# A change to a kernel

A Trainium2 kernel in Tile. Each change is traced through the code before it is run; then its result is given, and at the end why.

## The inputs

From the reference program:

~~~python
D_MODEL = 1024
BATCH = 1
SEQ = 1024
DEPTH = 1
MLA_HEADS = 8
QK_NOPE = 64
QK_ROPE = 32
V_HEAD = 64
Q_LORA = 256
KV_LORA = 128
ROPE_THETA = 10000.0
Q_BLOCK = 128
MLA_WIDTH = MLA_HEADS * V_HEAD
RWKV_HEADS = 8
RWKV_HEAD = 64
RWKV_WIDTH = RWKV_HEADS * RWKV_HEAD
DECAY_LORA = 64
A_LORA = 64
GATE_LORA = 128
GN_EPS = 64e-5
N_BRANCHES = 2
MIX_WIDTH = MLA_WIDTH + RWKV_WIDTH
FFN_HIDDEN = 2816
CONV_WIDTH = 3
NORM_EPS = 1e-6
MLA_COLS = Q_LORA + KV_LORA + QK_ROPE
RWKV_COLS = 3 * RWKV_WIDTH + A_LORA + 2 * DECAY_LORA + 2 * GATE_LORA
GATE_COLS = N_BRANCHES * D_MODEL
IN_COLS = MLA_COLS + RWKV_COLS + GATE_COLS
kernel_name = "hybrid_mla_rwkv7_gated_encoder"
~~~

The reference program's inputs, by name, type and shape:

~~~text
x: float32 [1, 1024, 1024]
positions: int32 [1, 1024]
norm_mix_g: float32 [1, 1024]
w_in: float32 [1, 1024, 4448]
b_gate: float32 [1, 2, 1024]
q_a_norm_g: float32 [1, 256]
kv_a_norm_g: float32 [1, 128]
w_uq: float32 [1, 256, 768]
w_ukv: float32 [1, 128, 1024]
qn_norm_g: float32 [1, 64]
qr_norm_g: float32 [1, 32]
kn_norm_g: float32 [1, 64]
kr_norm_g: float32 [1, 32]
shift_mu: float32 [1, 2, 1984]
w0: float32 [1, 2, 512]
w2: float32 [1, 2, 64, 512]
a0: float32 [1, 512]
a2: float32 [1, 64, 512]
g2: float32 [1, 2, 128, 512]
k_k: float32 [1, 512]
k_a: float32 [1, 512]
r_k: float32 [1, 8, 64]
ln_x_g: float32 [1, 512]
ln_x_b: float32 [1, 512]
w_o: float32 [1, 1024, 1024]
w_merge: float32 [1, 1024, 1024]
norm_ffn_g: float32 [1, 1024]
w_ffn_gate: float32 [1, 1024, 2816]
w_ffn_up: float32 [1, 1024, 2816]
ffn_conv_w: float32 [1, 3, 2816]
ffn_conv_b: float32 [1, 2816]
w_ffn_down: float32 [1, 2816, 1024]
~~~

## The kernel

This version passes the check below. Parts that the changes do not touch are left out, as marked.

~~~python
import math
from contextlib import ExitStack
import numpy as np
import concourse.bass as bass
import concourse.tile as tile
from concourse import mybir
from concourse._compat import with_exitstack
F32 = mybir.dt.float32
R = mybir.dt.float32r
I32 = mybir.dt.int32
AF = mybir.ActivationFunctionType
ALU = mybir.AluOpType
AX_X = mybir.AxisListType.X
PSUM = bass.MemoryType.PSUM
DRAM = bass.MemoryType.DRAM
D = 1024
T = 1024
FFN = 2816
NF = FFN // 128
NCH = 16
C = 64
NPAIR = 4
# ... lines 23 to 29 stand in the diff
C_GNE = 388
C_KKB = 389
C_ONE = 390
C_B64 = NCST = 391
NCONST = 519
KK_SHIFT = 22
SC_BUFS = 2
XORDER = (("w", 0, 0), ("x", 0), ("w", 1, 0), ("x", 1), ("w", 2, 0), *(("x", k) for k in range(2, 8)),
          ("m", 0, 0), ("m", 1, 0), ("m", 2, 0), ("m", 0, 1), ("m", 1, 1), ("m", 2, 1),
          *(("m", t, k) for k in (2, 3) for t in range(3)),
          ("w", 0, 1), ("w", 1, 1), ("w", 2, 1), *(("q", k) for k in range(8)), ("r",),
          *(("m", 0, k) for k in range(4, 8)), *(("m", 1, k) for k in range(4, 8)), ("s",), *(("m", 2, k) for k in range(4, 8)))
HS_BUFS = 7
LAG = 3
LATENCY = {
    "a0": 4000, "a1": 5000, "a2": 4000, "a3": 4000, "nm": 2100, "nz": 7020, "inv": 32000, "u": 10000, "y": 2125, "t": 2500,
    "b0": 5600, "b1": 0, "b2": 3720, "er": 2400, "ak": 2160, "sb": 4900, "bt": 1500, "hop": 1000, "gn": 4500, "last": 1500,
# ... lines 47 to 57 left out
GB = 2
HB = 2
# ... lines 60 to 64 left out
VSPEC = (
    ("gmix", 8), ("bgate", 16), ("mp", 16), ("mn", 16), ("gqa", 2), ("gkva", 1), ("gqn", 1), ("gkn", 1),
    ("gq1", 1), ("gq2", 1), ("gkr", 1), ("w0f", 4), ("w0b", 4), ("a0", 4), ("kk", 4), ("ka", 4), ("rk", 4),
    ("lng", 4), ("lnb", 4), ("gffn", 8), ("cw0", NF), ("cw1", NF), ("cw2", NF), ("cb", NF),
# ... lines 69 to 78 left out
def block_kernel(ctx: ExitStack, tc: tile.TileContext, a):
    nc = tc.nc
    V, S, G = nc.vector, nc.scalar, nc.gpsimd
    mult, add, sub = ALU.mult, ALU.add, ALU.subtract
    H = (slice(0, 64), slice(64, 128))
    NOSYNC = mybir.DependencyInfo(mybir.DependencyClass.NoSync, mybir.DependencyReason.DATA)
    def pool(name, bufs=1, side="left", space=bass.MemoryType.SB):
        return tc.tile_pool(name=name, bufs=bufs, side=side, space=space, reuse_waits="tile")
    def psum(name, bufs=1, side="left"):
        return tc.tile_pool(name=name, bufs=bufs, side=side, space=PSUM, reuse_waits="tile")
    cp = ctx.enter_context(pool("cp"))
    dr = ctx.enter_context(tc.tile_pool(name="dr", bufs=1, space=DRAM))
    SETS = {AF.Exp: "natural_log_exp_and_others", AF.Ln: "natural_log_exp_and_others", AF.Sigmoid: "sigmoid_and_others",
            AF.Tanh: "sigmoid_and_others", AF.Sin: "trig_and_small", AF.Silu: "silu_and_others"}
    cur = {"set": None, "load": None, "group": []}
    def act(out, in_, func, **kw):
        name = SETS.get(func)
        if name is None:
            return S.activation(out, in_, func, **kw)
        if name != cur["set"]:
            ld = S.preload_act_table_set(name)
            for g in cur["group"]:
                tc.add_manual_dep(ld.ins, g.ins.name, NOSYNC, reason="table set order")
            if cur["load"] is not None and not cur["group"]:
                tc.add_manual_dep(ld.ins, cur["load"].ins.name, NOSYNC, reason="table set order")
            cur.update(set=name, load=ld, group=[])
        i = S.activation(out, in_, func, **kw)
        tc.add_manual_dep(i.ins, cur["load"].ins.name, NOSYNC, reason="table set order")
        cur["group"].append(i)
        return i
    cst = cp.tile([128, NCST], F32, name="cst")
    nc.sync.dma_start(cst, a["consts"][:, 0:NCST])
    b64r = cp.tile([128, 128], R, name="b64r")
# ... lines 112 to 115 left out
    eps = cst[:, C_EPS:C_EPS + 1]
    gneps = cst[:, C_GNE:C_GNE + 1]
    kkb = cst[:, C_KKB:C_KKB + 1]
    def vc(name, i=0, rows=slice(0, 128)):
        o = VOFF[name] + i
        return vec[rows, o:o + 1]
    def dt(name, shape):
        return dr.tile(shape, F32, name=name)
    d_gate = [dt(f"d_gate{j}", [128, T]) for j in range(16)]
    d_gl = [dt(f"d_gl{d}", [128, T]) for d in range(2)]
    d_rw = {q: [dt(f"d_{q}{p}", [128, T]) for p in range(NPAIR)]
            for q in ("r", "v", "kk", "x1", "x2", "s0", "s1", "bo")}
    d_qh, d_ql = (dt(f"d_q{x}", [512, T]) for x in "hl")
    d_qrh, d_qrl = (dt(f"d_qr{x}", [128, 2, T]) for x in "hl")
    d_kh, d_kl = (dt(f"d_k{x}", [512, T]) for x in "hl")
    d_krh = dt("d_krh", [64, T])
    d_krl = dt("d_krl", [64, T])
    d_zero = dt("d_zero", [32, T])
    d_vh = dt("d_vh", [4, 128, 8, 128])
    d_vl = dt("d_vl", [4, 128, 8, 128])
    d_oa, d_ob = ([[dt(f"d_o{b}{x}{p}", [128, T]) for x in "hl"] for p in range(NPAIR)] for b in "ab")
    d_y0 = [dt(f"d_y0{j}", [128, T]) for j in range(8)]
    def halves(n=T):
        return [slice(i, i + 512) for i in range(0, n, 512)]
    def split(x, hi, lo, eng=None):
        S.copy(hi, x)
        (eng or G).tensor_tensor(out=lo, in0=x, in1=hi.bitcast(F32), op=sub)
    wpool = {}
    def wload(src, n, tag="w", bufs=None):
        wp = wpool[tag]
        raw = wp.tile([128, n], F32, tag=f"{tag}raw", name=f"{tag}raw")
        wpool["load"] = nc.sync.dma_start(raw, src)
        hi = wp.tile([128, n], R, tag=f"{tag}hi", name=f"{tag}hi", bufs=bufs)
        lo = wp.tile([128, n], R, tag=f"{tag}lo", name=f"{tag}lo", bufs=bufs)
        split(raw, hi, lo)
        return hi, lo
    def wcols(src, h):
        return wload(src[:, h * 512:(h + 1) * 512], 512, bufs=2)
    def mm3(ps, wh, wl, xs, first=True, last=True):
        n = len(xs)
        for k, (xh, xl) in enumerate(xs):
            ws = slice(k * 128, (k + 1) * 128)
            for hs in halves():
                nc.tensor.matmul(ps[:, hs], wh[:, ws], xh[:, hs], start=(first and k == 0), stop=False)
                nc.tensor.matmul(ps[:, hs], wh[:, ws], xl[:, hs], start=False, stop=False)
            for hs in halves():
                nc.tensor.matmul(ps[:, hs], wl[:, ws], xh[:, hs], start=False, stop=(last and k == n - 1))
    def mm32(ps, w, x, first=True, last=True):
        for hs in halves():
            nc.tensor.matmul(ps[:, hs], w, x[:, hs], start=first, stop=last)
    def rsqrt_(out, ss, scale, bias):
        act(out, ss, AF.Ln, scale=scale, bias=bias)
        act(out, out, AF.Exp, scale=-0.5)
    ctx.enter_context(tc.manual_schedule(engines={mybir.EngineType.PE}))
    sP = ExitStack()
    psA = sP.enter_context(psum("psA", 2, "right"))
    wpool["w"] = ctx.enter_context(pool("wpa", 2, side="right"))
    hp = ctx.enter_context(pool("hp", side="right"))
    def place(tag, name, dtype=R, shape=None):
        return hp.tile(shape or [128, T], dtype, tag=tag, name=name)
    hx = [(place(f"hh{k}", f"hh{k}"), place(f"hl{k}", f"hl{k}")) for k in range(8)]
    rstd = place("rstd", "rstd", F32)
    saL = ExitStack()
    psm = saL.enter_context(psum("psm", 2))
    ap_ = saL.enter_context(pool("ap"))
    cosT, sinT = (ap_.tile([128, T], F32, name=n) for n in ("cosT", "sinT"))
    cqh, cql = (ap_.tile([128, 2, T], R, name=n) for n in ("cqh", "cql"))
    ckh, ckl = (ap_.tile([128, T], R, name=n) for n in ("ckh", "ckl"))
    l1, l2 = (ap_.tile([128, T], F32, name=n) for n in ("l1", "l2"))
    a2w = ap_.tile([128, 512], F32, name="a2w")
    b16, onesr = (ap_.tile([128, 128], R, name=n) for n in ("b16", "onesr"))
    onef = ap_.tile([128, 128], F32, name="onef")
    G.memset(onef, 1.0)
    G.tensor_copy(onesr, onef)
    HT = (slice(0, 512), slice(512, 1024))
    nst = [0]
    def st1():
        return psA.tile([128, 512], F32, tag="st", name="st", bufs=3)
    def po1():
        return psA.tile([128, 512], F32, tag="po", name="po", bufs=1)
# ... lines 196 to 198 left out
    def up1():
        return psm.tile([128, 512], F32, tag="up", name="up")
    def ss1():
        return psm.tile([128, 512], F32, tag="ss", name="ss")
    def mmk(outs, wh, wl, x, first, last):
        xh, xl = x
        for o, hs in zip(outs, HT):
            nc.tensor.matmul(o, wh, xh[:, hs], start=first, stop=False)
            nc.tensor.matmul(o, wh, xl[:, hs], start=False, stop=False)
        for o, hs in zip(outs, HT):
            nc.tensor.matmul(o, wl, xh[:, hs], start=False, stop=last)
# ... lines 210 to 212 left out
    with pool("xp") as xp:
        xt = [xp.tile([128, T], F32, name=f"xt{k}") for k in range(8)]
        acc = xp.tile([128, T], F32, name="xacc")
        w3 = {}
        def wl3(t, h):
            raw = xp.tile([128, 512], F32, tag=f"raw{t}", name=f"raw{t}{h}")
            nc.sync.dma_start(raw, a["w_in"][t][:, h * 512:(h + 1) * 512])
            if h == 0:
                hi, lo = (xp.tile([128, 512], R, name=f"{n}{t}") for n in ("whi", "wlo"))
            else:
                hi, lo = (wpool["w"].tile([128, 512], R, tag=n, name=n, bufs=2) for n in ("whi", "wlo"))
            split(raw, hi, lo)
            w3[t, h] = hi, lo
        def ld(k):
            nc.sync.dma_start(xt[k], a["xT"][k * 128:(k + 1) * 128, :])
            hh, hl = hx[k]
            S.activation(hh, xt[k], AF.Copy, scale=vc("gmix", k))
            V.scalar_tensor_tensor(out=hl, in0=xt[k], scalar=vc("gmix", k), in1=hh.bitcast(F32), op0=mult, op1=sub)
        def square(k):
            if k == 0:
                S.activation(acc, xt[0], AF.Square)
            else:
                S.activation(xt[k], xt[k], AF.Square)
                G.tensor_tensor(out=acc, in0=acc, in1=xt[k], op=add)
        def mm(t, k):
            wh, wl = w3[t, k // 4]
            ws = slice(k % 4 * 128, (k % 4 + 1) * 128)
            mmk(first3[t], wh[:, ws], wl[:, ws], hx[k], k == 0, k == 7)
        def rotary_tables():
            posi = xp.tile([128, T], I32, name="posi")
            nc.sync.dma_start(posi, a["pos"].to_broadcast([128, T]))
# ... lines 244 to 247 left out
            for dst, off, fin in ((sinT, 0.0, 0.0), (cosT, 0.25, 0.5 * math.pi)):
                V.tensor_scalar(kq, ang, 1.0 / (2 * math.pi), off, op0=mult, op1=add)
                V.tensor_scalar(kq, kq, magic, -magic, op0=add, op1=add)
                src = ang
                rest = 2 * math.pi
                for bits in (8, 8, 8, 24):
# ... lines 254 to 260 left out
                    src = dst
# ... lines 262 to 268 left out
        for step in XORDER:
# ... lines 270 to 279 left out
            else:
                for hs in HT:
                    ss = ss1()
# ... lines 283 to 294 left out
        for x, hs in zip(ps, HT):
            V.tensor_tensor(out=q[:, hs], in0=x, in1=rstd[:, hs], op=mult)
    for q, ps in zip([*cqs, ckv], first3):
        evac(q, ps)
    nc.sync.dma_start(a2w, a["w_l1"])
    for dst, src in ((b64r, a["consts"][:, C_B64:]), (b16, a["b16"])):
# ... lines 301 to 304 left out
    om, on = VOFF["mp"], VOFF["mn"]
    V.tensor_tensor(out=c0, in0=vec[:, om:om + 16], in1=vec[:, on:on + 16], op=add)
# ... lines 307 to 313 left out
    def inproj(j, done):
        ps = big()
        for k in range(8):
            if k % 4 == 0:
                wh, wl = wcols(a["w_in"][j], k // 4)
            ws = slice(k % 4 * 128, (k % 4 + 1) * 128)
# ... lines 320 to 326 left out
        S.activation(out, u, AF.Identity, scale=c0[:, i:i + 1])
        V.scalar_tensor_tensor(out=out[:, 1:], in0=u[:, :-1], scalar=vc("mp", i), in1=out[:, 1:], op0=mult, op1=add)
        V.scalar_tensor_tensor(out=out[:, :-1], in0=u[:, 1:], scalar=vc("mn", i), in1=out[:, :-1], op0=mult, op1=add)
    def parted(x, hi=None, lo=None):
        if hi is None:
            hi, lo = t5("ghi", "ghi", GB, R), t5("glo", "glo", GB, R)
        S.copy(hi, x)
        G.tensor_tensor(out=lo, in0=x, in1=hi.bitcast(F32), op=sub)
        return hi, lo
    def parted2(x):
        hi, lo = tt("phi", dtype=R), tt("plo", dtype=R)
        return [parted(x[:, hs], hi[:, hs], lo[:, hs]) for hs in HT]
    def gsum(wts, parts):
        ss = ss1()
        for i, x in enumerate(parts):
            nc.tensor.matmul(ss, wts, x, start=(i == 0), stop=(i == 1))
        return ss
    now = [0.0]
    def mul(ps, w, x, **kw):
        now[0] += 213 if w.dtype == R else 853
        return nc.tensor.matmul(ps, w, x, **kw)
    def norm_cq():
        sq = [tt("sq") for _ in range(2)]
        for i in range(2):
            S.activation(sq[i], cqs[i], AF.Square)
        G.tensor_tensor(out=sq[0], in0=sq[0], in1=sq[1], op=add)
# ... lines 353 to 355 left out
        for x, hs in zip(pt, HT):
            rsqrt_(rs[:, hs], gsum(onesr, x), 1.0 / 256, eps)
        for i in range(2):
            V.scalar_tensor_tensor(out=cqs[i], in0=cqs[i], scalar=vc("gqa", i), in1=rs, op0=mult, op1=mult)
            split(cqs[i], cqh[:, i, :], cql[:, i, :], V)
        yield "cq"
    def norm_ckv():
        sq = tt("sq")
        S.activation(sq, ckv, AF.Square)
# ... lines 365 to 367 left out
        for x, hs in zip(pt, HT):
            rsqrt_(rs[:, hs], gsum(onesr, x), 1.0 / 128, eps)
        V.scalar_tensor_tensor(out=ckv, in0=ckv, scalar=vc("gkva"), in1=rs, op0=mult, op1=mult)
        split(ckv, ckh, ckl, V)
        yield "cq"
    def key_rope():
        kro = slice(64, 128)
        sq = tt("sqk")
        S.activation(sq[kro, :], l2[kro, :], AF.Square)
        yield "kr"
        rs = tt("rsk")
        for hs in HT:
            ss = ss1()
            mul(ss[kro], onef[kro, 0:64], sq[kro, hs], start=True, stop=True)
            rsqrt_(rs[kro, hs], ss[kro], 1.0 / 32, eps[kro])
        kr = tt("kr")
        V.scalar_tensor_tensor(out=kr[kro, :], in0=l2[kro, :], scalar=vc("gkr", 0, kro), in1=rs[kro, :], op0=mult, op1=mult)
        yield "kr2"
        A_, B_ = slice(64, 96), slice(96, 128)
        ka, kb = sq, rs
        V.tensor_tensor(out=ka[kro, :], in0=kr[kro, :], in1=cosT[kro, :], op=mult)
        V.scalar_tensor_tensor(out=kb[A_, :], in0=kr[B_, :], scalar=-1.0, in1=sinT[B_, :], op0=mult, op1=mult)
        V.tensor_tensor(out=kb[B_, :], in0=kr[A_, :], in1=sinT[A_, :], op=mult)
        V.tensor_tensor(out=ka[kro, :], in0=ka[kro, :], in1=kb[kro, :], op=add)
        for hs in HT:
            hi, lo = t5("hi", "hi", HB, R), t5("lo", "lo", HB, R)
            split(ka[kro, hs], hi[kro], lo[kro], V)
            for dst, src in ((d_krh, hi), (d_krl, lo)):
                for half in range(2):
                    nc.sync.dma_start(dst[half:32:2, hs], src[64 + 32 * half:80 + 32 * half, :].bitcast(F32))
        yield "kr3"
        z = tt("z")
        G.memset(z[0:64, :], 0.0)
        G.memset(z[32:33, :], 1.0)
        for dst, src in ((d_zero, z[0:32, :]), (d_krl[32:64, :], z[0:32, :]), (d_krh[32:64, :], z[32:64, :])):
            nc.sync.dma_start(dst, src)
        yield "kr3"
    def up(ps, wh, wl, xs, hs):
        n = len(xs)
        for k, (xh, xl) in enumerate(xs):
            ws = slice(k * 128, (k + 1) * 128)
            mul(ps, wh[:, ws], xh[:, hs], start=(k == 0), stop=False)
            mul(ps, wh[:, ws], xl[:, hs], start=False, stop=False)
            mul(ps, wl[:, ws], xh[:, hs], start=False, stop=(k == n - 1))
    cqx = [(cqh[:, i, :], cql[:, i, :]) for i in range(2)]
    ckx = [(ckh, ckl)]
    def t5(n, tag="hs", bufs=HS_BUFS, dtype=F32):
        return tt(n, tag, bufs, dtype, w=512)
    def lift(ps):
        q, sq = t5("q"), t5("sqh")
        S.activation(sq, ps, AF.Square)
        V.tensor_copy(q, ps)
        return q, sq
    def hnorm(sq, parts, wts, n, qs, gains):
        rsqrt_(sq, gsum(wts, parts), 1.0 / n, eps)
        for q, g in zip(qs, gains):
            V.scalar_tensor_tensor(out=q, in0=q, scalar=g, in1=sq, op0=mult, op1=mult)
    def mla_nope(j, isq):
        xs, src, g = ((cqx, "w_uq", gqs[:, 0:1]), (ckx, "w_uk", vc("gkn")))[0 if isq else 1]
        wh, wl = wload(a[src][j], 128 * len(xs), "s")
        for hs in HT:
            ps = up1()
            up(ps, wh, wl, xs, hs)
# ... lines 431 to 434 left out
            hi, lo = t5("hi", "hi", HB, R), t5("lo", "lo", HB, R)
            split(q, hi, lo, V)
            for qd, kd, x in ((d_qh, d_kh, hi), (d_ql, d_kl, lo)):
                nc.sync.dma_start((qd if isq else kd)[j * 128:(j + 1) * 128, hs], x.bitcast(F32))
            yield "nope2"
    def mla_rope():
        ws = [wload(a["w_uq"][4 + i], 256, "s") for i in range(2)]
        for hs in HT:
            two = []
            for i in range(2):
                ps = up1()
                up(ps, *ws[i], cqx, hs)
                two.append(lift(ps))
                yield "rope"
            (q1, s1), (q2, s2) = two
            G.tensor_tensor(out=s1, in0=s1, in1=s2, op=add)
            pt = parted(s1)
            yield "rope2"
            hnorm(s1, pt, b16, 32.0, [q1, q2], [gqs[:, 1:2], gqs[:, 2:3]])
            for half, op in enumerate((sub, add)):
                hi, lo = t5("hi", "hi", HB, R), t5("lo", "lo", HB, R)
                t, o = t5("t", "ht", 2), t5("o", "ht", 2)
                V.tensor_tensor(out=o, in0=two[half][0], in1=cosT[:, hs], op=mult)
                G.tensor_tensor(out=t, in0=two[1 - half][0], in1=sinT[:, hs], op=mult)
                V.tensor_tensor(out=o, in0=o, in1=t, op=op)
                split(o, hi, lo, V)
                for dst, src in ((d_qrh, hi), (d_qrl, lo)):
                    nc.sync.dma_start(dst[:, half, hs], src.bitcast(F32))
                yield "rope3"
    def mla_v():
        raw = t5("uvraw")
        nc.sync.dma_start(raw, a["w_uv"])
        wh, wl = (t5(n, "ht", 2, R) for n in ("uvh", "uvl"))
        split(raw, wh, wl)
        for kt in range(8):
            hi, lo = t5("vhi", "hi", HB, R), t5("vlo", "lo", HB, R)
            ps = up1()
            ks = slice(kt * 128, (kt + 1) * 128)
            mul(ps, ckh[:, ks], wh, start=True, stop=False)
            mul(ps, ckl[:, ks], wh, start=False, stop=False)
            mul(ps, ckh[:, ks], wl, start=False, stop=True)
            S.copy(hi, ps)
            V.tensor_tensor(out=lo, in0=ps, in1=hi.bitcast(F32), op=sub)
            for dst, src in ((d_vh, hi), (d_vl, lo)):
                nc.sync.dma_start(dst[:, :, kt, :].rearrange("a p c -> p a c"),
                                  src.bitcast(F32).rearrange("p (a c) -> p a c", a=4))
# ... lines 481 to 490 left out
    def rw_prep(p):
        cs = slice(p * 128, (p + 1) * 128)
        w2b = tp.tile([64, 128], F32, tag="w2b", name="w2b", bufs=2)
        nc.sync.dma_start(w2b, a["w_l2"][:, cs])
        at = keep(3, "at")
        for dst, wt, src, bias, key in (
            (at, a2w[0:64, cs], l1[0:64, :], vc("a0", p), None),
            (None, a2w[64:128, cs], l1[64:128, :], vc("w0f", p), "s0"),
            (None, w2b, l2[0:64, :], vc("w0b", p), "s1"),
        ):
            if dst is None:
                dst = tt("sg")
            for hs in HT:
                ps = up1()
                mul(ps, wt, src[:, hs], start=True, stop=True)
                act(dst[:, hs], ps, AF.Sigmoid, bias=bias)
                yield "lora"
            if key:
                nc.sync.dma_start(d_rw[key][p], dst)
# ... lines 510 to 512 left out
        S.activation(sq, kt, AF.Square, scale=vc("kk", p))
        pt = parted2(sq)
        kf = tt("kf")
        S.activation(kf, at, AF.Identity, scale=vc("ka", p), bias=ka1[:, p:p + 1])
        G.tensor_tensor(out=kf, in0=kf, in1=kt, op=mult)
        for h in range(2):
            nc.sync.dma_start(d_rw[("x2", "x1")[h]][p][H[h], :], kf[H[h], :])
        yield "kk"
        nr = tt("nr")
        for x, hs in zip(pt, HT):
            V.tensor_scalar(nr[:, hs], gsum(b64r, x), 1e-24, None, op0=ALU.max)
        act(nr, nr, AF.Ln, scale=float(2.0 ** KK_SHIFT))
        act(nr, nr, AF.Exp, scale=-0.5, bias=kkb)
        V.scalar_tensor_tensor(out=nr, in0=kt, scalar=vc("kk", p), in1=nr, op0=mult, op1=mult)
        nc.sync.dma_start(d_rw["kk"][p], nr)
        V.scalar_tensor_tensor(out=at, in0=at, scalar=-1.0, in1=nr, op0=mult, op1=mult)
        for h in range(2):
            nc.sync.dma_start(d_rw[("x1", "x2")[h]][p][H[h], :], at[H[h], :])
        yield "kk2"
        yield (p, 0)
        rk = kf
        V.scalar_tensor_tensor(out=rk, in0=rkv[p, 0], scalar=vc("rk", p), in1=kf, op0=mult, op1=mult)
        pt = parted2(rk)
        yield "rk"
        yield (p, 2)
        bo = tt("bo")
        for x, hs in zip(pt, HT):
            bs = gsum(b64r, x)
            V.tensor_tensor(out=bo[:, hs], in0=bs, in1=rkv[p, 2][:, hs], op=mult)
            yield "bo"
        nc.sync.dma_start(d_rw["bo"][p], bo)
    def gate_done(j):
        def done(ps):
# ... lines 546 to 552 stand in the diff
        act(l1[64:128, :], l1[64:128, :], AF.Tanh)
    def l2_done(ps):
        shift(ps, 1, l2)
        act(l2[0:64, :], l2[0:64, :], AF.Tanh)
    def gl_done(d):
        def done(ps):
            gl = tt("gl")
            shift(ps, 2 + d, gl)
            act(gl, gl, AF.Sigmoid)
            nc.sync.dma_start(d_gl[d], gl)
        return done
    lanes = [(LIVE[0], [], [], PACE[0]), (LIVE[1], [], [], PACE[1])]
    last = [0.0, 0.0]
    def parts(idle=False):
        while True:
            e = None
            for i, (live, run, todo, pace) in enumerate(lanes):
                while len(run) < live and todo:
                    run.append([now[0], todo.pop(0), i])
                for x in run:
                    if e is None and (idle or now[0] >= last[i] + pace) and (x[0] in rkv if isinstance(x[0], tuple) else x[0] <= now[0]):
                        e = x
            if e is None:
                if not idle or not any(run for _, run, _, _ in lanes):
                    return
                now[0] = min(e[0] for _, run, _, _ in lanes for e in run)
                continue
            i = e[2]
            last[i] = now[0]
            x = next(e[1], None)
            if x is None:
                lanes[i][1].remove(e)
            else:
                e[0] = x if isinstance(x, tuple) else now[0] + DELAY[x]
# ... lines 587 to 600 left out
    saL.close()
    scb_ = ExitStack()
    cbp = scb_.enter_context(pool("cbp"))
    smask = cbp.tile([128, 512], F32, name="smask")
    G.memset(smask, 1.0)
    G.memset(smask.rearrange("p (c t) -> p c t", t=C)[:, :, 0:1], 0.0)
    TTt = [cbp.tile([128, NCH, C], F32, name=f"TT{d}") for d in range(2)]
    for d in range(2):
        G.memset(TTt[d], 0.0)
    wpool["g"] = ctx.enter_context(pool("gp", side="right"))
    sb = ExitStack()
    pw = sb.enter_context(psum("pw"))
    eq = sb.enter_context(pool("eq"))
    wk = sb.enter_context(pool("wk"))
    def v3(t):
        return t.rearrange("p (c t) -> p c t", t=C)
    def scb():
        return pw.tile([128, 512], F32, tag="sc", name="sc", bufs=SC_BUFS)
    def ctb():
        return pw.tile([128, 2, C], F32, tag="ct", name="ct", bufs=CT_BUFS)
# ... lines 621 to 623 left out
    def half(src):
        t = wk.tile([128, 512], F32, tag="ld", name="ld", bufs=4)
        nc.sync.dma_start(t, src)
# ... lines 627 to 634 left out
    def prep_a(p, w, n, q):
        hts = (HT[w], HT[1 - w])
        Pp = wk.tile([128, NCH, C + 1], F32, tag="Pp", name="Pp")
        iP = wk.tile([128, NCH, C], F32, tag="iP", name="iP")
        pin, pex, last = Pp[:, :, 1:65], Pp[:, :, 0:64], Pp[:, :, 64:65]
        G.memset(Pp[:, :, 0:1], 1.0)
        sg = [half(d_rw[f"s{d}"][p][:, hts[d]]) for d in range(2)]
        x1 = [half(d_rw["x1"][p][:, hts[d]]) for d in range(2)]
        yield "a0", 0
        for d in range(2):
            t = sg[d] if d == 0 else sg[d][:, ::-1]
            after("dve", V.tensor_tensor_scan(t, smask, t, 0.0, mult, add))
            after("act", act(of(d, pin), dirs(d, sg[d]), AF.Exp, scale=-DECAY))
            act(of(d, iP), dirs(d, sg[d]), AF.Exp, scale=DECAY)
        pcs = wk.tile([128, NCH], F32, tag="pcs", name="pcs", bufs=3)
        V.tensor_copy(pcs[:, :, None], last)
# ... lines 651 to 653 left out
        BK = [wk.tile([128, 8, 128], F32, tag="BK", name="BK", bufs=3) for _ in range(2)]
        AXk = [wk.tile([128, 8, C], F32, tag="AXk", name="AXk", bufs=3) for _ in range(2)]
        def times(eng, key, dst, src, f, cs):
            for hf in range(2):
                for d in range(2):
                    after(key, eng.tensor_tensor(out=dst[hf][:, 4 * d:4 * d + 4, cs], in0=dirs(d, src[d])[:, hf],
                                                 in1=of(d, f)[:, hf], op=mult))
        times(G, "pool", BK, x1, iP, H[0])
        times(V, "dve", AXk, kk, pex, H[0])
        x2 = [half(d_rw["x2"][p][:, hts[d]]) for d in range(2)]
        q.update(BK=BK, AXk=AXk)
        yield "a2", 0
        times(G, "pool", BK, x2, iP, H[1])
        yield "a3", 0
        NM = take("NM", n, [128, NCH, C])
        for c0_ in (0, 8):
            ps = scb()
            p3 = ps.rearrange("p (c t) -> p c t", t=C)
            for c in range(8):
                for h, hs in enumerate(H):
# ... lines 674 to 677 left out
        dn = dr.tile([2, 2, NCH, 32, 32], F32, tag="dn", name="dn", bufs=2)
# ... lines 679 to 687 left out
        G.memset(Ti, 0.0)
        for i in range(2):
            V.tensor_copy(Ti.rearrange("p t j -> p (t j)")[:, 16 * i:16 * i + 496:33], cst[:, C_TI + i:C_TI + i + 1].to_broadcast([128, 16]))
        for s in range(31):
# ... lines 692 to 697 left out
            V.tensor_tensor(out=Ti[:, s + 1:32, 0:nj], in0=Ti[:, s + 1:32, 0:nj], in1=tm[:, 0:nt, 0:nj], op=add)
        Tq = wk.tile([128, 16, 32], F32, tag="tm", name="Tq")
        S.copy(Tq, Ti.rearrange("p t j -> p j t"))
        dT = dr.tile([2, 2, 16, 2 * NCH, 32], F32, tag="dT", name="dT", bufs=2)
        dU = dr.tile([2, 32, 2 * NCH, 16], F32, tag="dU", name="dU", bufs=2)
# ... lines 703 to 719 left out
        ps = scb()
        p3 = ps.rearrange("p (c q j) -> p c q j", q=2, j=16)
        for c in range(NCH):
            for h in range(2):
                ia, ib = slice(h * 64, h * 64 + 32), slice(h * 64 + 32, h * 64 + 64)
                nc.tensor.matmul(p3[ib, c], NM[ia, c, 32:64], U[ia, :, c, :], start=True, stop=True)
        for h in range(2):
            ib = slice(h * 64 + 32, h * 64 + 64)
            for i in range(2):
                (S.copy if i else V.tensor_copy)(Y[ib].rearrange("p c (j q) -> p c j q", q=2)[:, :, :, i], p3[ib, :, i, :])
        yield "y", 1300
        ps = scb()
        p3 = ps.rearrange("p (c t) -> p c t", t=32)
        for c in range(NCH):
            for h in range(2):
                ia, ib = slice(h * 64, h * 64 + 32), slice(h * 64 + 32, h * 64 + 64)
                nc.tensor.matmul(p3[ia, c], Y[ib, c, :], TT[ib, c, 32:64], start=True, stop=True)
        for h in range(2):
            ia = slice(h * 64, h * 64 + 32)
            (S.copy if h else V.tensor_copy)(TT[ia, :, 32:64], p3[ia])
        q.update(TT=TT)
        yield "t", 1300
    def prep_b(p, w, n, q, hf):
        t0 = (HT[w].start + 256 * hf, HT[1 - w].stop - 256 * (hf + 1))
        cols = [slice(t, t + 256) for t in t0]
        c8 = slice(8 * hf, 8 * hf + 8)
        def two(key):
            t = wk.tile([128, 512], F32, tag="ld", name="ld2", bufs=4)
# ... lines 748 to 753 left out
        rings["AXr"].append(e)
        AXr, e[2] = e[1], 2 * n + hf
        for d in range(2):
            for h, hs in enumerate(H):
# ... lines 758 to 777 left out
        for h, hs in enumerate(H):
            nc.sync.dma_start(Ek[hs, :, h, :], AXk[hs])
        ps = scb()
# ... lines 781 to 787 left out
        G.tensor_tensor(out=BK, in0=BK, in1=q["pcs"][:, c8, None].to_broadcast([128, 8, 128]), op=mult)
# ... lines 789 to 800 left out
    def chain(w, q, osb):
# ... lines 802 to 830 left out
        for i in range(8):
            fin = w == 1 and i == 7
            first = w == 0 and i == 0
# ... lines 834 to 913 left out
        for h, hs in enumerate(H):
# ... lines 915 to 946 left out
        def tile(self, shape, dtype, tag, name):
            return place(self.tags[tag], name, dtype, shape)
    def open_attention():
# ... lines 950 to 957 left out
        for i in range(2):
            for out, src in ((vh[i], one), (vl[i], smask[:, 0:1])):
                src = src[:, None, :].to_broadcast([128, 4, 64])
# ... lines 961 to 980 left out
        hs = HT[part]
# ... lines 982 to 986 left out
        for dst, src in ((vh, d_vh), (vl, d_vl)):
# ... lines 988 to 1000 left out
        V.tensor_tensor(out=mx, in0=mx2[:, :, 0], in1=mx2[:, :, 1], op=ALU.max)
# ... lines 1002 to 1011 left out
    def attention():
# ... lines 1013 to 1038 left out
        for h in range(8):
# ... lines 1040 to 1042 left out
            for q2 in range(2):
                qs = HT[q2]
                for kt in range(8):
                    ks = slice(kt * 128, (kt + 1) * 128)
# ... lines 1047 to 1050 left out
                    pe = wpool["w"].tile([128, 512], F32, tag="wraw", name="pe")
                    act(pe, ps, AF.Exp)
                    npl[0] += 1
                    if npl[0] % 3:
                        ph, pl = (wpool["w"].tile([128, 512], R, tag=t, name=n) for t, n in (("whi", "ph"), ("wlo", "pl")))
                    else:
                        ph = wpool["g"].tile([128, 512], R, tag="gt", name="ph")
                        pl = place("rstd", "pl", R, [128, 512])
                    S.copy(ph, pe)
                    G.tensor_tensor(out=pl, in0=pe, in1=ph.bitcast(F32), op=sub)
# ... lines 1061 to 1063 left out
                    late.append((h, q2, kt, ph, pl))
# ... lines 1065 to 1067 left out
                    elif step == 1 and h == 7:
                        o0.append(fetch(d_oa[0], [eq.tile([128, T], R, tag=t, name="o") for t in ("qh0", "kh0")]))
                    while done < min(18, 18 * (step - 3) // 9):
                        cost += next(nxt, 0)
# ... lines 1072 to 1076 left out
        first.append(wrows(w_o(0, 0), 0, NPAIR))
        o0.append(fetch(d_oa[1], [place(f"h{x}0", "o") for x in "hl"], True))
        first.append(wrows(w_o(0, 1), 0, NPAIR))
# ... lines 1080 to 1082 left out
    first = []
    def wrows(src, k, n):
        return wload(src[:, k * 128:min(k + 4, n) * 128], 128 * min(4, n - k), bufs=2)
    def w_o(br, j):
        return a["w_o"][j, :, br * 512:(br + 1) * 512]
    def product(ps, src, xs, n=None):
        n = n or len(xs)
        for k in range(n):
            if k % 4 == 0:
                wh, wl = first.pop(0) if first else wrows(src, k, n)
            ws = slice(k % 4 * 128, (k % 4 + 1) * 128)
            mmk(ps, wh[:, ws], wl[:, ws], xs[k], k == 0, k == n - 1)
            yield 1280
    def branch(br, j, xs, ps, gt):
        i = nc.sync.dma_start(gt, d_gate[8 * br + j])
        tc.add_manual_dep(i.ins, fetched[0].ins.name, NOSYNC, reason="after the branch's operands")
        fetched[:] = [i]
        for k, ns in enumerate(product(ps, w_o(br, j), xs, NPAIR)):
            if k == 2:
                act(gt, gt, AF.Sigmoid, bias=vc("bgate", 8 * br + j))
            elif k == 3:
                for x, hs in zip(ps, HT):
                    V.tensor_tensor(out=gt[:, hs], in0=x, in1=gt[:, hs], op=mult)
            yield ns
    fetched = []
    def fetch(src, tiles, late=False):
        for x, d in zip(tiles, src):
            fetched[:] = [nc.sync.dma_start(x.bitcast(F32), d)]
            if late:
                tc.add_manual_dep(fetched[0].ins, wpool["load"].ins.name, NOSYNC, reason="after the weights")
        return tiles
    def branch0():
        xs = [*o0]
        for j in range(0, 8, 2):
            gts = [place(("hh3", "hl3", "rstd")[i % 3], "y0", F32) for i in (j, j + 1)]
            two_ = [branch(0, j + i, xs, big(), gts[i]) for i in range(2)]
            for k, i in ((0, 0), (1, 0), (2, 0), (0, 1), (1, 1), (2, 1), (3, 0), (3, 1)):
                x = next(two_[i])
                if len(xs) < 4:
                    q = len(xs)
                    xs.append(fetch(d_oa[q], [place(f"h{c}{q - 1}", "o") for c in "hl"]))
                yield x
                if k == 3:
                    for _ in two_[i]:
                        pass
# ... lines 1128 to 1149 left out
    class Job:
# ... lines 1151 to 1165 left out
        def run(self):
            nonlocal now
            step = self.steps[self.k]
            x = next(self.gen, None)
# ... lines 1170 to 1174 left out
    class Norm:
# ... lines 1176 to 1180 left out
        def run(self):
            nonlocal now
            x = next(self.gen, None)
# ... lines 1184 to 1201 left out
    def fill():
        nonlocal now, due
        x = next(dn, None)
# ... lines 1205 to 1207 left out
        else:
            now += x
            due -= x
            recent.append((now, x))
    def sparse_():
        while recent and recent[0][0] < now - WINDOW:
            recent.pop(0)
        return due > -math.inf and sum(x for _, x in recent) < DENSE_MIN
    for u, (p, w) in enumerate(units):
        osb = wk.tile([128, 2, 512], F32, tag="osb", name="osb", bufs=2)
        ch = chain(w, qs_[u], osb)
        for k in range(26):
# ... lines 1220 to 1231 left out
            if next(ch, None) is None:
# ... lines 1233 to 1238 left out
        while norm and norm.gen:
            norm.run()
        norm = Norm(gnorm(p, w, osb))
        norm.run()
    while norm.gen:
        if norm.at <= now:
            norm.run()
            norm.at = now + LATENCY["last"]
        else:
            fill()
    xs = [fetch(d_ob[p], [place(f"h{x}{4 + p}", "o") for x in "hl"]) for p in range(NPAIR)]
    for _ in dn:
        pass
    sb.close()
    scb_.close()
# ... lines 1254 to 1264 stand in the diff
        ps = psc[nps[0] % len(psc)].tile([128, T], F32, tag="b4", name="b4")
        return ps, [ps[:, hs] for hs in HT]
# ... lines 1267 to 1294 stand in the diff
            S.activation(rs2, x2[:, j, :], AF.Square)
# ... lines 1296 to 1338 stand in the diff
    c[:, C_ID:C_ID + 128] = np.eye(128)
    c[:, C_B64:C_B64 + 128] = p[:, None] // 64 == p[None, :] // 64
    c[:, C_ONE] = 1.0
    c[:, C_CTR:C_CTR + 128] = np.eye(128) - (p[:, None] // 64 == p[None, :] // 64) / 64.0
    s, t = p[:, None] % 64, np.arange(64)[None, :]
    c[:, C_MF:C_MF + 64] = s < t
    c[:, C_MF + 64:C_MF + 128] = s <= t
    for i in range(2):
        c[:, C_TI + i] = p // 16 % 2 == i
    inv = np.float32(10000.0) ** (-np.arange(0, 32, 2, dtype=np.float32) / np.float32(32))
    c[:, C_FREQ] = inv.astype(np.float32)[p % 16]
    c[:, C_EPS] = EPS
    c[:, C_GNE] = GN_EPS
    c[:, C_KKB] = 0.5 * KK_SHIFT * math.log(2.0)
    return c
def _tiles(w):
    k, n = w.shape
    return np.ascontiguousarray(w.reshape(k // 128, 128, n // 128, 128).transpose(2, 1, 0, 3).reshape(n // 128, 128, k))
def _cols(v):
    return np.asarray(v).reshape(-1, 128).T
def _layout(x):
# ... lines 1360 to 1362 left out
    z16 = np.zeros((D, 16), f)
# ... lines 1364 to 1366 left out
    for p in range(4):
        for q in range(3):
            blocks.append(w[:, m0 + q * 512 + p * 128:m0 + q * 512 + (p + 1) * 128])
    blocks.append(w[:, m0 + 1984:])
# ... lines 1371 to 1376 left out
    def sh(m):
# ... lines 1378 to 1382 left out
    vals = {
        "gmix": _cols(g["norm_mix_g"][0]), "bgate": _cols(g["b_gate"][0].reshape(-1)), "mp": sh(mu[0]), "mn": sh(mu[1]),
# ... lines 1385 to 1389 left out
        "ka": _cols(g["k_a"][0]), "rk": _cols(g["r_k"][0].reshape(-1)), "lng": _cols(g["ln_x_g"][0]),
        "lnb": _cols(g["ln_x_b"][0]), "gffn": _cols(g["norm_ffn_g"][0]), "cw0": _cols(g["ffn_conv_w"][0, 0]),
        "cw1": _cols(g["ffn_conv_w"][0, 1]), "cw2": _cols(g["ffn_conv_w"][0, 2]), "cb": _cols(g["ffn_conv_b"][0]),
    }
    vecs = np.concatenate([vals[n] for n, _ in VSPEC], 1)
    return {
        "xT": g["x"][0].T, "pos": g["positions"].astype(np.int32), "consts": _consts(),
        "b16": (np.arange(128)[:, None] // 16 == np.arange(128)[None, :] // 16).astype(f), "vecs": vecs,
        "w_in": win, "w_uq": _tiles(uq), "w_uk": _tiles(ukv[:, :, 0:64].reshape(128, 512)),
        "w_uv": ukv[:, :, 64:128].reshape(128, 512),
        "w_l1": np.concatenate([g["a2"][0], g["w2"][0, 0]], 0), "w_l2": g["w2"][0, 1],
        "g2": g["g2"][0].transpose(1, 0, 2),
        "w_o": _tiles(g["w_o"][0]), "w_merge": _tiles(g["w_merge"][0]),
        "w_fg": _tiles(g["w_ffn_gate"][0]), "w_fu": _tiles(g["w_ffn_up"][0]), "w_fd": _tiles(g["w_ffn_down"][0]),
    }
def kernel(**inputs):
# ... lines 1406 to 1412 stand in the diff
        block_kernel(tc, aps)
    r = run_bass_kernel_spmd(nc, [arrays], core_ids=[0])
    return np.ascontiguousarray(r.results[0]["outT"].T)[None]
~~~

## The check

Each version is built for the chip and then run in the instruction-level simulator with its race detector on. The run must end, and the outputs must be finite and agree with the reference within bounds. A version can fail by a data race, a semaphore race, a deadlock, NaN or inf, wrong values, a read of memory that it has not written, or a refusal by the build. The simulator fills memory that was never written with NaN and refuses most reads of bytes that still belong to an earlier tile. Tile gives a tile its slot at its first write; tiles of one tag take their slots in the order in which the code first writes them, while other ready work may be reordered; a deadlock over slots is found when the kernel is built.

## Change 1, to the kernel above

~~~diff
--- before.py
+++ after.py
@@ -23,7 +23,7 @@
 DECAY = math.exp(-0.5)
 GN_EPS = 64e-5
 EPS = 1e-6
-GROUPS = ((0, 6), (6, 12), (12, 17), (17, 22))
+GROUPS = ((0, 3), (3, 6), (6, 9), (9, 12), (12, 15), (15, 18), (18, 20), (20, 22))
 C_ID, C_CTR, C_MF, C_TI = 0, 128, 256, 384
 C_FREQ = 386
 C_EPS = 387
@@ -546,7 +546,7 @@
             for x, hs in zip(ps, HT):
                 gt = wpool["g"].tile([128, 512], F32, tag="gt", name="gt")
                 V.tensor_tensor(out=gt, in0=x, in1=rstd[:, hs], op=mult)
-                (G if j >= 14 else nc.sync).dma_start(d_gate[j][:, hs], gt)
+                (S if j >= 14 else nc.sync).dma_start(d_gate[j][:, hs], gt)
         return done
     def l1_done(ps):
         shift(ps, 0, l1)
@@ -1254,11 +1254,11 @@
     xp2 = ctx.enter_context(pool("xp2"))
     x2 = xp2.tile([128, 8, T], F32, name="x2")
     rs2 = xp2.tile([128, T], F32, name="rs2")
-    y2, tl = ExitStack(), ExitStack()
+    bq = ctx.enter_context(pool("bq"))
+    y2 = ExitStack()
     yq = y2.enter_context(pool("yq"))
     yx = [(yq.tile([128, T], R, name=f"yh{j}"), yq.tile([128, T], R, name=f"yl{j}")) for j in range(8)]
-    yp = tl.enter_context(pool("yp"))
-    psc = [ctx.enter_context(psum("psc", 2))]
+    psc = [y2.enter_context(psum("psc", 2))]
     nps = [0]
     def big4():
         nps[0] += 1
@@ -1267,28 +1267,53 @@
     sP.close()
     for j in range(8):
         if j == 2:
-            psc.append(ctx.enter_context(psum("psc1", 2, "right")))
-        y0 = yp.tile([128, T], F32, tag="y0", name="y0", bufs=2)
+            psc.append(y2.enter_context(psum("psc1", 2, "right")))
+        y0 = bq.tile([128, T], F32, tag=f"b{j % 2}", name="y0")
         nc.sync.dma_start(y0, d_y0[j])
-        y = yp.tile([128, T], F32, tag="gt", name="gt", bufs=2)
+        y = bq.tile([128, T], F32, tag=f"b{2 + j % 2}", name="gt")
         for _ in branch(1, j, xs, big4()[1], y):
             pass
         V.tensor_tensor(out=y, in0=y, in1=y0, op=add)
         split(y, *yx[j], V)
         i = nc.sync.dma_start(x2[:, j, :], a["xT"][j * 128:(j + 1) * 128, :])
         tc.add_manual_dep(i.ins, fetched[0].ins.name, NOSYNC, reason="after the branch's operands")
-    tl.close()
-    h2x = []
+    def quarters(pairs):
+        return [tuple(p[k // 2][:, HT[k % 2]] for p in pairs) for k in range(4)]
+    def in_hp(i, n):
+        return quarters([[place(f"h{x}{i + q}", f"{n}{x}") for q in range(2)] for x in "hl"])
+    def in_pool(pl, n, i):
+        return quarters([[pl.tile([128, T], R, tag=f"b{i + 2 * c + q}", name=f"{n}{x}{q}") for q in range(2)] for c, x in enumerate("hl")])
+    B11, U1, B21, B22 = in_hp(0, "b11"), in_hp(2, "t1"), in_hp(4, "b21"), in_hp(6, "b22")
+    U2, U3 = in_pool(bq, "t2", 0), in_pool(bq, "t3", 4)
+    tq = y2.enter_context(pool("tq"))
     acc = place("rstd", "acc2", F32)
+    def scaled(dst, src, g):
+        S.activation(dst[0], src, AF.Copy, scale=g)
+        V.scalar_tensor_tensor(out=dst[1], in0=src, scalar=g, in1=dst[0].bitcast(F32), op0=mult, op1=sub)
     for j in range(8):
         ps, two_ = big4()
         for _ in product(two_, a["w_merge"][j], yx):
             pass
         V.tensor_tensor(out=x2[:, j, :], in0=ps, in1=x2[:, j, :], op=add)
-        h2x.append((place(f"hh{j}", "h2h"), place(f"hl{j}", "h2l")))
-        hh, hl = h2x[j]
-        S.activation(hh, x2[:, j, :], AF.Copy, scale=vc("gffn", j))
-        V.scalar_tensor_tensor(out=hl, in0=x2[:, j, :], scalar=vc("gffn", j), in1=hh.bitcast(F32), op0=mult, op1=sub)
+        k, g = j % 4, vc("gffn", j)
+        x1, x2_ = (x2[:, j, hs] for hs in HT)
+        if j < 4:
+            scaled(B11[k], x1, g)
+            d = tq.tile([128, 512], F32, tag="d", name="d")
+            G.tensor_tensor(out=d, in0=x2_, in1=x1, op=sub)
+            scaled(U1[k], d, g)
+        else:
+            g0, x10, x20 = vc("gffn", k), *(x2[:, k, hs] for hs in HT)
+            scaled(B21[k], x1, g)
+            scaled(B22[k], x2_, g)
+            d = tq.tile([128, 512], F32, tag="d", name="b12")
+            S.activation(d, x20, AF.Copy, scale=g0)
+            t3 = tq.tile([128, 512], F32, tag="t3", name="t3f")
+            V.scalar_tensor_tensor(out=t3, in0=x2_, scalar=g, in1=d, op0=mult, op1=sub)
+            split(t3, *U3[k], V)
+            t2 = tq.tile([128, 512], F32, tag="t2", name="t2f")
+            V.scalar_tensor_tensor(out=t2, in0=x10, scalar=g0, in1=t3, op0=mult, op1=add)
+            split(t2, *U2[k], V)
         if j == 0:
             S.activation(acc, x2[:, j, :], AF.Square)
         else:
@@ -1296,43 +1321,125 @@
             G.tensor_tensor(out=acc, in0=acc, in1=rs2, op=add)
     y2.close()
     fp = ctx.enter_context(pool("fp"))
-    ones = fp.tile([128, 128], F32, name="ones")
+    pd = ctx.enter_context(psum("pd", 8))
+    U4 = in_pool(fp, "t4", 0)
+    def bank():
+        return pd.tile([128, 512], F32, tag="bank", name="bank")
+    def f5(n, bufs=1):
+        return fp.tile([128, 512], F32, tag=n, name=n, bufs=bufs)
+    ones = f5("u3")[:, 0:128]
     G.memset(ones, 1.0)
-    sh = fp.tile([128, 6, T], R, name="sh")
-    sl = fp.tile([128, 6, T], R, name="sl")
-    def ft(n, tag):
-        return fp.tile([128, T], F32, tag=tag, name=n, bufs=2)
+    for k in range(4):
+        t = f5("up", 1)
+        V.scalar_tensor_tensor(out=t, in0=x2[:, 4 + k, HT[0]], scalar=vc("gffn", 4 + k), in1=U2[k][0].bitcast(F32), op0=mult, op1=sub)
+        V.tensor_tensor(out=t, in0=t, in1=U2[k][1].bitcast(F32), op=sub)
+        split(t, *U4[k], V)
+    nraw, nwt = [0], [0]
+    def raw_():
+        nraw[0] += 1
+        if nraw[0] % 6 == 0:
+            return wpool["g"].tile([128, 512], F32, tag="gt", name="ra")
+        return f5("ra", 5)
+    def parts_(x, n=512):
+        nwt[0] += 1
+        if nwt[0] % 3 == 0:
+            hi, lo = (fp.tile([128, 512], R, tag=t, name=t) for t in ("wh", "wl"))
+        else:
+            hi, lo = (wpool["w"].tile([128, 512], R, tag=t, name=t) for t in ("whi", "wlo"))
+        hi, lo = hi[:, 0:n], lo[:, 0:n]
+        split(x, hi, lo)
+        return hi, lo
+    def quarter(ps, w, xs, first):
+        for k, (xh, xl) in enumerate(xs):
+            ws = slice(k * 128, (k + 1) * 128)
+            for m, (wt, x) in enumerate(((w[0], xh), (w[0], xl), (w[1], xh))):
+                nc.tensor.matmul(ps, wt[:, ws], x, start=(first and k == 0 and m == 0), stop=(k == 3 and m == 2), skip_group_check=True)
+    sh, sl = {}, {}
+    def gate_up(f):
+        def load(w, h):
+            t = raw_()
+            nc.sync.dma_start(t, a[w][f][:, HT[h]])
+            return t
+        A11, A21, A22 = load("w_fu", 0), load("w_fg", 0), load("w_fg", 1)
+        s1, s2 = raw_(), raw_()
+        A12 = load("w_fu", 1)
+        ba, bb, bc = bank(), bank(), bank()
+        quarter(ba, parts_(A11), B11, True)
+        p1 = f5("p1")
+        S.copy(p1, ba)
+        V.tensor_tensor(out=s1, in0=A21, in1=A22, op=add)
+        V.tensor_tensor(out=s2, in0=s1, in1=A11, op=sub)
+        V.tensor_tensor(out=A21, in0=A11, in1=A21, op=sub)
+        quarter(bb, parts_(s2), U2, True)
+        u2 = f5("u2")
+        V.tensor_tensor(out=u2, in0=bb, in1=p1, op=add)
+        if f == 0:
+            for hs in HT:
+                ss = bank()
+                nc.tensor.matmul(ss, ones, acc[:, hs], start=True, stop=True)
+                rsqrt_(rs2[:, hs], ss, 1.0 / D, eps)
+        quarter(bc, parts_(s1), U1, True)
+        V.tensor_tensor(out=s2, in0=A12, in1=s2, op=sub)
+        yield
+        quarter(bb, parts_(A21), U3, False)
+        u3 = f5("u3")
+        V.tensor_tensor(out=u3, in0=bb, in1=p1, op=add)
+        quarter(ba, parts_(A12), B21, False)
+        u = fp.tile([128, T], F32, tag="u", name="u")
+        V.tensor_tensor(out=u[:, HT[1]], in0=bc, in1=u3, op=add)
+        quarter(bb, parts_(A22), U4, False)
+        V.tensor_tensor(out=u[:, HT[0]], in0=bb, in1=p1, op=add)
+        V.tensor_tensor(out=u, in0=u, in1=rs2, op=mult)
+        quarter(bc, parts_(s2), B22, False)
+        cv = fp.tile([128, T], F32, tag="cv", name="cv")
+        S.activation(cv, u, AF.Identity, scale=vc("cw1", f), bias=vc("cb", f))
+        V.scalar_tensor_tensor(out=cv[:, 1:], in0=u[:, :-1], scalar=vc("cw0", f), in1=cv[:, 1:], op0=mult, op1=add)
+        V.scalar_tensor_tensor(out=cv[:, :-1], in0=u[:, 1:], scalar=vc("cw2", f), in1=cv[:, :-1], op0=mult, op1=add)
+        act(cv, cv, AF.Silu)
+        G.tensor_tensor(out=cv, in0=cv, in1=rs2, op=mult)
+        up = f5("up")
+        V.tensor_tensor(out=cv[:, HT[0]], in0=ba, in1=cv[:, HT[0]], op=mult)
+        V.tensor_tensor(out=up, in0=bc, in1=u2, op=add)
+        V.tensor_tensor(out=cv[:, HT[1]], in0=up, in1=cv[:, HT[1]], op=mult)
+        sh[f], sl[f] = (fp.tile([128, T], R, tag=t, name=t, bufs=3) for t in ("sh", "sl"))
+        split(cv, sh[f], sl[f], V)
+        yield
+    def down(f0, f1, last):
+        n = f1 - f0
+        def weights(j):
+            t = wpool["w"].tile([128, n * 128], F32, tag="wraw", name="wraw")
+            nc.sync.dma_start(t, a["w_fd"][j, :, f0 * 128:f1 * 128])
+            return parts_(t, n * 128)
+        def mm(two_, w, k):
+            ws = slice(k * 128, (k + 1) * 128)
+            mmk(two_, w[0][:, ws], w[1][:, ws], (sh[f0 + k], sl[f0 + k]), k == 0, k == n - 1)
+        def out(j, two_):
+            for o, hs in zip(two_, HT):
+                V.tensor_tensor(out=x2[:, j, hs], in0=o, in1=x2[:, j, hs], op=add)
+            if last:
+                nc.sync.dma_start(a["outT"][j * 128:(j + 1) * 128, :], x2[:, j, :])
+        j0 = 0
+        if last:
+            j0 = 3
+            js = [([bank(), bank()], weights(j)) for j in range(3)]
+            for k in range(n):
+                for two_, w in js:
+                    mm(two_, w, k)
+            for j, (two_, _) in enumerate(js):
+                out(j, two_)
+        for j in range(j0, 8):
+            two_, w = [bank(), bank()], weights(j)
+            for k in range(n):
+                mm(two_, w, k)
+            out(j, two_)
     for gi, (f0, f1) in enumerate(GROUPS):
         for f in range(f0, f1):
-            pg, two_ = big4()
-            for _ in product(two_, a["w_fg"][f], h2x):
-                pass
-            if f == 0:
-                ss = big4()[0]
-                mm32(ss, ones, acc)
-                rsqrt_(rs2, ss, 1.0 / D, eps)
-            u = ft("u2", "f2")
-            V.tensor_tensor(out=u, in0=pg, in1=rs2, op=mult)
-            pu, two_ = big4()
-            for _ in product(two_, a["w_fu"][f], h2x):
-                pass
-            cv = ft("cv", "f0")
-            S.activation(cv, u, AF.Identity, scale=vc("cw1", f), bias=vc("cb", f))
-            V.scalar_tensor_tensor(out=cv[:, 1:], in0=u[:, :-1], scalar=vc("cw0", f), in1=cv[:, 1:], op0=mult, op1=add)
-            V.scalar_tensor_tensor(out=cv[:, :-1], in0=u[:, 1:], scalar=vc("cw2", f), in1=cv[:, :-1], op0=mult, op1=add)
-            sg = ft("sg2", "f1")
-            act(sg, cv, AF.Silu)
-            G.tensor_tensor(out=sg, in0=sg, in1=rs2, op=mult)
-            V.tensor_tensor(out=sg, in0=pu, in1=sg, op=mult)
-            split(sg, sh[:, f - f0, :], sl[:, f - f0, :], V)
-        n = f1 - f0
-        for j in range(8):
-            ps, two_ = big4()
-            for _ in product(two_, a["w_fd"][j, :, f0 * 128:f1 * 128], [(sh[:, k, :], sl[:, k, :]) for k in range(n)]):
-                pass
-            V.tensor_tensor(out=x2[:, j, :], in0=ps, in1=x2[:, j, :], op=add)
-            if gi == len(GROUPS) - 1:
-                nc.sync.dma_start(a["outT"][j * 128:(j + 1) * 128, :], x2[:, j, :])
+            part = gate_up(f)
+            next(part)
+            if f == f0 and gi:
+                down(*GROUPS[gi - 1], False)
+            next(part)
+    down(*GROUPS[-1], True)
 def _consts():
     c = np.zeros((128, NCONST), np.float32)
     p = np.arange(128)
@@ -1406,7 +1513,7 @@
     import concourse.bacc as bacc
     from concourse.bass_utils import run_bass_kernel_spmd
     arrays = {k: np.ascontiguousarray(v) for k, v in _layout(inputs).items()}
-    nc = bacc.Bacc("TRN2", target_bir_lowering=False, num_devices=1)
+    nc = bacc.Bacc("TRN2", target_bir_lowering=False, num_devices=1, dynamic_dma_scratch_size=1024)
     aps = {n: nc.dram_tensor(n, v.shape, mybir.dt.from_np(v.dtype), kind="ExternalInput").ap() for n, v in arrays.items()}
     aps["outT"] = nc.dram_tensor("outT", (D, T), F32, kind="ExternalOutput").ap()
     with tile.TileContext(nc, schedule_with_timeline_sim=True) as tc:
~~~

### Trace

1. Hunks in order.
   - `GROUPS`: four groups become eight, of three or two f each.
   - `gate_done`: the stores of `d_gate[14]` and `d_gate[15]` move from the Pool queue to the Activation queue.
   - Tail setup: `bq` (tags b0 to b7) replaces `yp`; both `psc` pools move into `y2`.
   - Merge loop: `h2x` becomes `B11`, `U1`, `B21`, `B22` (hp tags), `U2`, `U3` (bq) and scratch `tq`.
   - FFN: pool `fp` is rebuilt, `pd` takes 8 banks, `U4` is added, with a seven-product `gate_up` and a `down` deferred into the next group.
   - Builder: `dynamic_dma_scratch_size=1024`.

2. `GROUPS`: (0,3),(3,6),(6,9),(9,12),(12,15),(15,18),(18,20),(20,22) covers 0 to 21 once, and no width exceeds 3. `weights` takes n*128 ≤ 384 columns of a 512-wide `wraw`, so it fits.

3. Queue change: `S.dma_start(d_gate[j][:, hs], gt)` is a plain fp32 copy, no cast. The Trainium skill's DMA page puts plain transfers on either HWDGE issuer, so it is legal. Tile tracks the store before the tile's reuse and before the later `branch` load of `d_gate`. With 1024 bytes of scratch, is another Pool DMA starved? The one printed Pool DMA is the one removed; every other printed start is on `nc.sync`. Lines left out could hold one, and they decide nothing here.

4. Pool order. Left SBUF: xp2, bq, then yq and tq inside `y2`. PSUM left has psc and right has psc1, both in `y2`. `y2.close()` pops tq, psc1, psc, yq: last in, first out on each side. `sP.close()` has already freed psA. So `psum("pd", 8)`, 8 × 2 KiB = 16 KiB, finds every bank free of an open pool.

5. Space, merge phase, in bytes per partition. xp2 32768+4096; bq 8×4096=32768; yq 16×4096=65536; tq 3×2048=6144; hp 17×4096=69632; wpa 3 tags×2×2048=12288; gp 2048. The sum is 225280. The printed cp tiles: cst 1564 (1568 padded), b64r 512, and the vectors, 192 columns, 768. Together 228128. The active partition is 229376, less 1024 of scratch = 228352, leaving at most 224. `c0` at 16 columns is 64, and `ka1` and `gqs` are small if they sit in cp; their allocation is left out. It is narrow, but the printed sum fits.

6. FFN phase: U4 16384, u3 2048, up 2048, ra 10240, wh and wl 4096, p1 2048, u2 2048, u 4096, cv 4096, sh and sl 6×4096=24576. That totals 71680, exactly yq+tq (65536+6144). The peak does not rise. The scratch reduction is what makes both phases fit.

7. Algebra. Let A11, A12 be the `w_fu` halves, A21, A22 the `w_fg` halves; B11, B12 are k 0–3 in the two time halves, B21, B22 are k 4–7.
   - U1 = (x2_−x1)g = B12−B11. `t3` = B22−B12. `t2` = B11+t3 = B22−U1. U4 = B21−U2.
   - `ba` = A11·B11 = P1. `bb` = (A21+A22−A11)·U2 = P6; `u2` = P6+P1. `bc` = (A21+A22)·U1 = P5.
   - `bb` += (A11−A21)·U3 = P7; `u3` = P1+P6+P7. Gate second half = bc+u3 = P5+u3, correct. `bb` += A22·U4, and U4 is the negated usual T4, so bb+p1 is the first gate half, correct.
   - `ba` += A12·B21 is up first half. `bc` += (A12−s2)·B22, plus `u2`, is up second half.
   
   Multiplication by `rs2` covers both operands: `u` before the convolution, `cv` after Silu.

8. Is any in-place operand overwritten early? `s2 = A12 - s2` follows `quarter(bb, parts_(s2), U2, True)`, whose split took copies. `A21 = A11 - A21` comes after `s1` used A21. `parts_(A11)` precedes. All are tracked accesses in code order.

9. Operand contents: `quarters` gives index k → pair k//2, half k%2. B11 takes hh0, hh1, hl0, hl1; U1 2–3; B21 4–5; B22 6–7. First merge trip j=0 writes B11[0] and U1[0]; j=4 writes B21[0], B22[0], U3[0], U2[0] from x2[:,0] and x2[:,4]; j=7 writes the fourth ones. Every one of these quarters is written before `fp`. Old hp tenants, the `xs` in 4–7, end with branch 1, before `product` on yx in PE order.

10. `bq` tags: y0 uses b0/b1 and gt b2/b3, alternating by j. U2 reclaims b0–b3 at j=4, after the j=7 `split(y, *yx[j], V)`. No holder needs an instruction that comes after its claimant.

11. PSUM written bits. `start` is set only for the first matmul of the first quarter of each bank; the second quarter into the same tile has start False, after reads by `S.copy(p1, ba)` and `u2`. The PSUM page allows a synchronised read mid-group, and the bits stay set until another first matmul in that bank. Each tile is a whole bank, so no other group clears them. A later accumulation against a VectorE read is a tracked write-after-read. Each VectorE add has one PSUM input.

12. Bank slots. Across `down`, ba, bb and bc are held; five remain, and each j takes two, with release after `out`. Would round-robin slots deadlock? Slots come from a free pool at first write, so held banks are passed over. At f=0 the two `ss` make at most five. The last `down` holds 3×2=6, the last f's banks having been read by then.

13. Weight slots: `parts_` sends each third call to wh/wl (1 slot) and the others to whi/wlo (2 slots). Three weight sets live in the last `down`: any three consecutive counts include one multiple of 3, so 1+2 slots suffice. `wraw` frees after its split.

14. Raw slots: per f the counts are A11 1, A21 2, A22 3, s1 4, s2 5, A12 6. So A12 always goes to gt and ra holds five. First writes in ra are A11, A21, A22, s1, s2, matching the tile order. The next f's A11 waits on reads that come earlier in code. Closed for f=0, f=10 and f=21.

15. `sh`/`sl` with bufs=3: f=0,1,2 fill them; f=3 runs its first part, then `down(0,3)`, and only then writes sh[3]. For f=20, `down(18,20)` comes first likewise. `p1`, `u2` and gt survive `down` untouched, as `down` never names them.

16. The remaining names: `ones` sits in the u3 slot and is last read at f=0's `ss`, before u3 is written. `acc` lies in rstd and is finished at j=7. `rs2` is rewritten by `rsqrt_` before the first `u * rs2`. `up` is a local inside `gate_up`. U4 reads x2 before any `down` adds to it. GpSimd touches only SBUF in the new code.

17. Precision: each sum is formed in fp32, then split into hi and lo with three products, as the merge does. Cancellation among the seven products costs perhaps a few bits. That leaves a small chance of wrong values, below the likely bounds.

18. Weighing: no certain fault is found. The riskiest new access is the second accumulation into `bb` after the read for `u2`; the start condition `first and k == 0 and m == 0`, one bank per tile and `skip_group_check=True` close it. Residual risks are the narrow margin against unseen cp tiles and a possible unseen Pool DMA with small scratch. The forecast is a pass.

Verdict before the run: it passes the check (chance of passing: 80 in 100).

### Result

The version passed the check. It also gave the right result on a Trainium2 chip.

## Why change 1 passed

A near version deadlocked:

~~~text
DeadlockException: Deadlock detected!
Tile wraw_14368 (needed by I-14369, InstDMACopy from kernel.py::1411) is waiting for a slot of tag 'wraw' (without tag= or offset=, a tile's tag is its name) of pool 'wpa' (bufs=2); all of that tag's slots are held by wraw_14245, wraw_14249.
Tile whi_14482 (needed by I-14484, InstTensorCopy from kernel.py::141) is waiting for a slot of tag 'whi' (without tag= or offset=, a tile's tag is its name) of pool 'wpa' (bufs=2); all of that tag's slots are held by whi_14398, whi_14426.
[cut]
~~~

From that version to this one:

~~~diff
--- before.py
+++ after.py
@@ -1324,10 +1324,10 @@
     pd = ctx.enter_context(psum("pd", 8))
     U4 = in_pool(fp, "t4", 0)
-    ones = fp.tile([128, 128], F32, name="ones")
-    G.memset(ones, 1.0)
     def bank():
         return pd.tile([128, 512], F32, tag="bank", name="bank")
     def f5(n, bufs=1):
         return fp.tile([128, 512], F32, tag=n, name=n, bufs=bufs)
+    ones = f5("u3")[:, 0:128]
+    G.memset(ones, 1.0)
     for k in range(4):
         t = f5("up", 1)
@@ -1338,7 +1338,7 @@
     def raw_():
         nraw[0] += 1
-        if nraw[0] % 3 == 0:
-            return wpool["w"].tile([128, 512], F32, tag="wraw", name="wraw")
-        return f5("ra", 4)
+        if nraw[0] % 6 == 0:
+            return wpool["g"].tile([128, 512], F32, tag="gt", name="ra")
+        return f5("ra", 5)
     def parts_(x, n=512):
         nwt[0] += 1
@@ -1408,5 +1408,5 @@
         n = f1 - f0
         def weights(j):
-            t = raw_()[:, 0:n * 128]
+            t = wpool["w"].tile([128, n * 128], F32, tag="wraw", name="wraw")
             nc.sync.dma_start(t, a["w_fd"][j, :, f0 * 128:f1 * 128])
             return parts_(t, n * 128)
~~~

The easiest break is slot ownership across the first yield in `gate_up`. `A21`, `A22`, `s2` and `A12` are filled before it and read after it, and `down` runs in between.

In the near version `raw_` sent every third call to `wraw` (two slots), and `weights` called `raw_` too. Entering f=3 the count is 18, so A22 is call 21 and A12 is call 24. Both take `wraw`. In `down(0,3)`, j=0 and j=1 are calls 25 and 26 in `ra`; j=2 is call 27 and needs `wraw`. Its holders' last reads are splits written after `down`; they first write `whi` and `wlo` tiles, which take their slots after `down`'s, and PE, whose matmuls free those slots, follows written order. The message's `wraw` line names an InstDMACopy at kernel.py::1411, which by the hunk header is the `dma_start` in the near version's `weights`, so it is a load of this kind; A22 and A12 fit `wraw_14245` and `wraw_14249`. The `whi` line is part of the same cycle.

Here `if nraw[0] % 6 == 0:` puts each A12 in `gt`, `return f5("ra", 5)` holds the other five, and `weights` takes `wraw` by itself, which nothing holds across `down`. The rule comes from the message: a tile waits while all its tag's slots are held. Moving `ones` into the `u3` slot only saves space.

The trace in hindsight. No step that the verdict rests on is false. Step 10 has one wrong detail: U2 claims `b0` and `b2` at j=4 but `b1` and `b3` only at j=6, since `quarters` moves to the second tile at k=2; the later claim is harmless. Steps 13 to 15 decided it: `wraw` is freed after its split, five `ra` slots meet five tiles per f, A12 always takes `gt`, and `down` does not name `gt`. The trace does not say outright that A21, A22 and s2 also survive `down`, though its slot count covers them. Steps 3 and 5 rested partly on left-out lines, and step 17 guessed at the precision loss. The result settles these for this build and check: the narrow margin was enough, the small scratch held, and the values stayed within bounds. The right result on the chip comes from its own run, apart from the simulator's pass.

To carry over. When a generator yields with tiles still to be read and other code runs before it resumes, list the tags it holds and check that the code in between needs no slot of a tag whose slots are all held.
